# A change to a kernel

A Trainium2 kernel in Tile. Each change is traced through the code before it is run; then its result is given, and at the end why.

## The inputs

From the reference program:

~~~python
D_MODEL = 1024
BATCH = 1
SEQ = 256
DEPTH = 1
D_MIX = D_MODEL
D_CONV = D_MIX // 2
CONV_GROUPS = 8
D_GLA = D_MIX - D_CONV
GLA_HEADS = 4
HEAD_V = D_GLA // GLA_HEADS
HEAD_K = HEAD_V // 2
D_GLA_K = GLA_HEADS * HEAD_K
GATE_RANK = 16
GATE_NORMALIZER = 16.0
CHUNK = 64
D_FF = 2816
CONV_WIDTH = 3
EPS = 1e-6
SPLIT_SIZES = (D_CONV, D_CONV, D_CONV,
               D_GLA_K, D_GLA_K, D_GLA, D_GLA,
               GATE_RANK, GATE_RANK)
D_IN = sum(SPLIT_SIZES)
QBLK = 128
P_DIM = 256
MLA_HEADS = 8
Q_LORA = 256
KV_LORA = 128
NOPE_D = 64
ROPE_D = 32
V_D = 64
ROPE_THETA = 10000.0
ML_HEADS = 4
ML_HD = 128
ML_W = ML_HEADS * ML_HD
CONV_K = 4
MIX_W = MLA_HEADS * V_D + ML_W
IN_W = Q_LORA + KV_LORA + ROPE_D + ML_W + ML_W + ML_HEADS + ML_HEADS
N_GROUPS = 4
EXPERTS_PER_GROUP = 8
N_EXPERTS = N_GROUPS * EXPERTS_PER_GROUP
TOP_K = 2
D_EXPERT = 256
MOE_BLK = 128
_drawn_inputs = setup_inputs
def setup_inputs(seed=0):
    out = dict(first_inputs(seed))
    for name, value in second_inputs(seed + 1).items():
        if name != "x":
            out[name + "_2"] = value
    return out
def setup_inputs(seed=0):
    import zlib
    import numpy as np
    out = dict(_drawn_inputs(seed))
    spreads = {}
    factors = {'gate_bias_fwd': 2.871,
     'gate_bias_bwd': 2.804,
     'q_norm_g_2': 8.0,
     'kv_norm_g_2': 7.984,
     'conv_b_2': 3.882,
     'b_igate_2': 64.0,
     'mh_norm_g_2': 13.791,
     'ml_skip_2': 24.863,
     'b_router_group_2': 64.0,
     'b_router_expert_2': 42.057,
     'norm_ple_g_2': 64.0,
     'norm_ffn_g_2': 6.189}
    for name, (base, spread) in spreads.items():
        noise = np.random.default_rng([zlib.crc32(name.encode()), seed]).standard_normal(out[name].shape)
        drawn = base * np.exp(spread * noise) if base else spread * noise
        out[name] = jnp.asarray(drawn.astype(out[name].dtype))
    for name, factor in factors.items():
        out[name] = (out[name] * factor).astype(out[name].dtype)
    return out
~~~

## The kernel

This version passes the check below. Parts that the changes do not touch are left out, as marked.

~~~python
import math
from contextlib import ExitStack
import numpy as np
import concourse.bass as bass
import concourse.tile as tile
from concourse import mybir
FT = mybir.dt.float32
FR = mybir.dt.float32r
BF = mybir.dt.bfloat16
I32 = mybir.dt.int32
U32 = mybir.dt.uint32
AF = mybir.ActivationFunctionType
OP = mybir.AluOpType
AX = mybir.AxisListType
PSUM = bass.MemoryType.PSUM
T = 256
D = 1024
KT = 8
FF = 22
EPS = 1e-6
LAG = 2
COLS = {}
def _col_layout():
    at = 0
# ... lines 25 to 51 left out
    def activation(self, out, in_, func, **kw):
        name = self.SETS.get(func)
        if name:
            self.table(name)
        i = self.eng.activation(out, in_, func, **kw)
        if name:
            if self.load is not None:
                self.order(i.ins, self.load)
            self.users.append(i.ins)
        return i
class Kern:
    def __init__(self, ctx, tc, I, out, dump=None):
        self.ctx, self.tc, self.I, self.out, self.dump = ctx, tc, I, out, dump
        self.nc = tc.nc
        self.V, self.A, self.PE, self.SP, self.G = self.nc.vector, Act(tc), self.nc.tensor, self.nc.sync, self.nc.gpsimd
    def col(self, name, i=0, rows=slice(None)):
        at, n = COLS[name]
        return self.cols[rows, at + i:at + i + 1]
    def copy_r(self, out, in_, scale=1.0):
        self.A.activation(out, in_, AF.Copy, scale=scale)
    def split(self, hl, src, scale=None):
        if scale is None:
            self.A.activation(hl[:, 0], src, AF.Copy)
            self.V.tensor_tensor(hl[:, 1], src, hl[:, 0].bitcast(FT), op=OP.subtract)
        else:
            self.A.activation(hl[:, 0], src, AF.Copy, scale=scale)
            self.V.scalar_tensor_tensor(hl[:, 1], src, scale, hl[:, 0].bitcast(FT), op0=OP.mult, op1=OP.subtract)
    def mm3(self, ps, wH, wL, xH, xL, first, last):
        mm = self.PE.matmul
        mm(ps, wH, xH, start=first, stop=False, skip_group_check=True)
        mm(ps, wH, xL, start=False, stop=False, skip_group_check=True)
        mm(ps, wL, xH, start=False, stop=last, skip_group_check=True)
    def mm(self, ps, lhsT, rhs, first=True, last=True):
        self.PE.matmul(ps, lhsT, rhs, start=first, stop=last, skip_group_check=True)
    def rsqrt(self, out, src):
        self.A.activation(out, src, AF.Ln, bias=self.epsc[:, 0:1])
        self.A.activation(out, out, AF.Exp, scale=-0.5)
    def acc(self, name="acc"):
        return self.pp.tile([128, 512], FT, name=name, tag="acc", bufs=4)
    def bank(self, name="mm"):
        return self.pp.tile([128, 512], FT, name=name, tag="mm", bufs=4)
# ... lines 93 to 102 left out
    def _load(self):
        j = self.n_load
        if j < len(self.pages):
            src, n = self.pages[j]
# ... lines 107 to 110 left out
    def _prep(self):
        u = self.n_prep
        pg, i = self.where[u]
        while pg not in self.raw_t:
            self._load()
        hl = self.wring.tile([128, 2, 1024], FR, name="hl", tag="hl", bufs=self.hl_bufs)
# ... lines 117 to 132 left out
    def strips(self, extra=None, bank=None):
        bank = bank or self.bank
        ps = [bank(), bank()]
# ... lines 136 to 154 left out
    def run(self):
        tc, nc, ctx = self.tc, self.nc, self.ctx
        self.const = ctx.enter_context(tc.tile_pool(name="const", bufs=1))
# ... lines 158 to 164 left out
        self.lp = ctx.enter_context(tc.tile_pool(name="long", bufs=1, reuse_waits="tile"))
        with tc.tile_pool(name="b1", bufs=1) as self.b1:
# ... lines 167 to 171 left out
        if self.dump in ("x1", "x2"):
# ... lines 173 to 177 left out
    def consts(self):
        nc, V, A, G = self.nc, self.V, self.A, self.G
        c = self.const
        jp = self.bm.tile([128, 128], I32, name="jp")
        G.iota(jp, pattern=[[1, 128]], base=0, channel_multiplier=-1)
        self.ident = c.tile([128, 128], FT, name="ident")
        V.tensor_scalar(self.ident, jp, 0, None, op0=OP.is_equal)
        self.ident1 = self.bm.tile([128, 128], FT, name="ident1")
        V.tensor_scalar(self.ident1, self.ident, 1.0, None, op0=OP.add)
        self.upper = c.tile([128, 128], I32, name="upper")
        V.tensor_scalar(self.upper, jp, 0, None, op0=OP.is_gt)
        self.ones = c.tile([128, 128], FT, name="ones")
        G.memset(self.ones, 1.0)
        self.onesh = c.tile([128, 128], FT, name="onesh")
        G.memset(self.onesh, 1.0 / 128)
    def mixer(self, bm_cm):
        nc, V, A, G, PE, SP = self.nc, self.V, self.A, self.G, self.PE, self.SP
        I, b1, c, bm = self.I, self.b1, self.const, self.bm
        mm, mm3, col = self.mm, self.mm3, self.col
# ... lines 197 to 214 left out
        xHL = self.lp.tile([128, 2, KT, T], FR, name="xHL", tag="hlA")
# ... lines 216 to 218 left out
        for kt in range(KT):
# ... lines 220 to 226 left out
        for kt in range(0, KT, 2):
# ... lines 228 to 241 left out
        for kt in range(KT):
# ... lines 243 to 250 left out
        V.scalar_tensor_tensor(q, pq, 0.125, rb_b2, op0=OP.mult, op1=OP.mult)
        V.tensor_tensor(k, pk, rb_b2, op=OP.mult)
        V.tensor_tensor(rb2, rb, rb, op=OP.mult)
# ... lines 254 to 262 left out
        for s in range(4):
            src = ppre[s // 2][:, (s % 2) * T:(s % 2 + 1) * T]
            A.activation(e[:, s], src, AF.Abs, bias=col("gate_bias", s))
            V.tensor_scalar(mn[:, s], src, col("gate_bias", s), 0.0, op0=OP.add, op1=OP.min)
        A.activation(e, e, AF.Exp, scale=-1.0)
        A.activation(e, e, AF.Ln, bias=self.epsc[:, 1:2])
# ... lines 269 to 274 left out
        for d, m in ((0, 63), (1, 64)):
            sl = cum[:, 2 * d:2 * d + 2]
# ... lines 277 to 281 left out
        A.activation(en, cmf, AF.Exp, scale=-1.0 / 16)
        A.activation(ep, cmf, AF.Exp, scale=1.0 / 16)
        A.activation(fac, fac, AF.Exp, scale=1.0 / 16)
# ... lines 285 to 289 left out
        for u in range(4):
            hl = self.take().rearrange("p a (k m) -> p a k m", k=2)
# ... lines 292 to 305 left out
        ps = [[self.acc() for r in range(2)] for d in range(2)]
        at = bm.tile([128, 2, 2, 2, 128], FT, name="at")
# ... lines 308 to 328 left out
        for g, pg in enumerate(self.strips()):
# ... lines 330 to 358 left out
        pc, pv_ = self.strips()
        gcr, u0 = cvt("gcr"), cvt("u")
        V.tensor_tensor(gcr, pc, rb2_b2, op=OP.mult)
        V.tensor_tensor(u0, pv_, gcr, op=OP.mult)
        po = [self.acc(), self.acc()]
# ... lines 364 to 366 left out
        for g in range(2):
# ... lines 368 to 374 left out
            sl = slice(2 * g, 2 * g + 2)
# ... lines 376 to 383 left out
        pb, pc = self.strips()
        conv_out(0, u0, pb)
        gcr, u1 = cvt("gcr"), cvt("u")
        V.tensor_tensor(gcr, pc, rb2_b2, op=OP.mult)
        pv_, pb = self.strips()
        V.tensor_tensor(u1, pv_, gcr, op=OP.mult)
        conv_out(2, u1, pb)
        acc = [self.acc() for _ in range(4)]
        order = (0, 1, 4, 5, 6, 7, 2, 3)
        for n, kt in enumerate(order[:6]):
# ... lines 394 to 397 left out
        xHL = self.lp.tile([128, 2, KT, T], FR, name="xHL2", tag="hlA")
# ... lines 399 to 402 left out
    def boundary(self, acc, xT, g_post, g_next, xHL):
        V, A, b1, mm, col = self.V, self.A, self.b1, self.mm, self.col
        sq = b1.tile([128, KT, T], FT, name="sqy", tag="w8", bufs=3)
        y = b1.tile([128, KT, T], FT, name="yg", tag="w8", bufs=3)
        ps = self.bank()
# ... lines 408 to 418 left out
        for b in range(4):
            sl = slice(2 * b, 2 * b + 2)
# ... lines 421 to 427 left out
        ps = self.bank()
        for kt in range(KT):
            self.mm(ps[:, 0:T], self.onesD, self.sq[:, kt], kt == 0, kt == KT - 1)
        self.rsqrt(out, ps[:, 0:T])
    def feed_forward(self):
        V, A, b1, mm, col, tc = self.V, self.A, self.b1, self.mm, self.col, self.tc
        ff_cm = tc.tile_pool(name="ff", bufs=1, reuse_waits="tile")
        ff = ff_cm.__enter__()
        self.b2c_cm = tc.tile_pool(name="b2c", bufs=1, side="right", reuse_waits="tile")
        self.b2c = self.b2c_cm.__enter__()
        r2 = b1.tile([128, T], FT, name="rn", tag="rp", bufs=2)
        acc = [self.acc() for _ in range(4)]
        NG = FF // 2
        aHL = {}
        for n in range(NG + 1):
            if n < NG:
                pg = self.strips()
# ... lines 445 to 449 left out
                for h in range(2):
                    V.tensor_tensor(w[:, 2 * h:2 * h + 2], pg[h], rb, op=OP.mult)
                    for s in range(2):
                        j = 2 * h + s
                        i = h * FF + 2 * n + s
                        A.activation(u[:, j], w[:, j], AF.Copy, scale=col("conv_ffn", 44 + i))
                        V.scalar_tensor_tensor(u[:, j, 1:], w[:, j, :-1], col("conv_ffn", i), u[:, j, 1:], op0=OP.mult,
                                               op1=OP.add)
                        V.scalar_tensor_tensor(u[:, j, :-1], w[:, j, 1:], col("conv_ffn", 88 + i), u[:, j, :-1],
# ... lines 459 to 462 left out
                aHL[n] = ff.tile([128, 2, 2, T], FR, name="aHL", tag="aHL", bufs=3)
                self.split(aHL[n], u[:, 2:4])
            if n:
                a = aHL.pop(n - 1)
                if n == NG:
                    self.rows_product(acc, [self.take(), self.take()], [a[:, :, 0], a[:, :, 1]], False, True)
                    self.pump()
                else:
                    for j in range(2):
                        self.rows_product(acc, [self.take()], [a[:, :, j]], n == 1 and j == 0, False)
                        self.pump()
            if n == 2:
                self.consts2(ff)
            if n == 4:
# ... lines 477 to 483 stand in the diff
        ff_cm.__exit__(None, None, None)
        if self.dump == "x2":
            self.SP.dma_start(self.out, self.x2T)
    def bcast_rows(self, ap, n, rows=128):
        return bass.AP(tensor=ap.tensor, offset=ap.offset, ap=[[0, rows], [1, n]])
    def consts2(self, ff):
        V, A, G, SP, c, b2c, I, col = self.V, self.A, self.G, self.SP, self.const, self.b2c, self.I, self.col
        self.w_m = b2c.tile([128, 3, 4, 128], FT, name="w_m")
        SP.dma_start(self.w_m, I["w_m"])
        self.wr = c.tile([128, KT, 36], FT, name="wr")
# ... lines 494 to 501 stand in the diff
        pi_ = ff.tile([128, T], I32, name="pos_i", tag="cv", bufs=3)
        G.dma_start(pi_[r], self.bcast_rows(I["pos"], T, 64))
        cs = self.cs = b2c.tile([128, T], FT, name="cs")
        G.memset(cs[0:64], 1.0)
        ang = ff.tile([128, T], FT, name="ang", tag="cv", bufs=3)
        kk = ff.tile([128, T], FT, name="kk", tag="cv", bufs=3)
        V.tensor_copy(ang[r], pi_[r])
        V.tensor_scalar(ang[r], ang[r], col("rope", 0, r), None, op0=OP.mult)
        V.tensor_scalar(kk[r], ang[r], 1.0 / (2 * math.pi), col("rope", 1, r), op0=OP.mult, op1=OP.add)
        V.tensor_scalar(kk[r], kk[r], 12582912.0, None, op0=OP.add)
# ... lines 512 to 514 left out
        V.tensor_scalar(ang[r], ang[r], col("rope", 2, r), 3.1415925, op0=OP.add, op1=OP.min)
        V.tensor_scalar(ang[r], ang[r], -3.1415925, None, op0=OP.max)
        A.activation(cs[r], ang[r], AF.Sin)
        V.tensor_scalar(cs[r], cs[r], col("rope", 3, r), None, op0=OP.mult)
        tri = self.tri = b2c.tile([128, 384], FT, name="tri")
        G.memset(tri, 0.0)
        for a0 in (0, 256):
            G.affine_select(out=tri[:, a0:a0 + 128], in_=tri[:, a0:a0 + 128], pattern=[[1, 128]], base=0,
                            channel_multiplier=-1, compare_op=OP.is_ge, fill=1e30)
        sel = self.sel = b2c.tile([128, 4, 128], FT, name="sel")
        G.memset(sel, 1.0)
        G.affine_select(out=sel, in_=sel, pattern=[[-1, 4], [0, 128]], base=-32, channel_multiplier=1,
                        compare_op=OP.is_equal, fill=0.0)
        rep = self.rep = b2c.tile([128, 64], FT, name="rep")
        for i in range(2):
            for j in range(2):
                V.tensor_copy(rep[64 + 32 * i:96 + 32 * i, 32 * j:32 * j + 32], self.ident[0:32, 0:32])
        mrow = self.mrow = b2c.tile([128, 128], BF, name="mrow")
        mcol = self.mcol = b2c.tile([128, 2, 512], BF, name="mcol")
        G.memset(mrow, 0.0)
        G.memset(mrow[0:1, 0:64], 1.0)
        G.memset(mcol, 0.0)
        G.memset(mcol[0:1, 0].rearrange("p (a k) -> p a k", a=4)[:, :, 64:128], -1e30)
        G.memset(mcol[0:1, 1].rearrange("p (a k) -> p a k", a=2)[:, :, 192:256], -1e30)
        self.rows = b2c.tile([128, 3, T], FT, name="rows")
        G.memset(self.rows, 0.0)
    def block2(self):
        tc, nc, c = self.tc, self.nc, self.const
        V, A, G, PE, SP, I = self.V, self.A, self.G, self.PE, self.SP, self.I
        mm, mm3, col = self.mm, self.mm3, self.col
        lp = self.lp
        b2_cm = tc.tile_pool(name="b2", bufs=1, reuse_waits="tile")
        b2 = b2_cm.__enter__()
        x2T, r3, cs = self.x2T, self.r3, self.cs
# ... lines 549 to 567 left out
        V.tensor_tensor(fz[g], pmi[g, 0], r3[g], op=OP.mult)
# ... lines 569 to 571 left out
        A.activation(fe[g], fz[g], AF.Abs, bias=col("gate_if", 1, g))
        A.activation(fe[g], fe[g], AF.Exp, scale=-1.0)
        A.activation(fe[g], fe[g], AF.Ln, bias=self.epsc[g, 1:2])
# ... lines 575 to 580 left out
        A.activation(rr, rr, AF.Exp, scale=-0.5)
# ... lines 582 to 588 left out
        V.tensor_tensor_scan(out=bb[g], data0=fz[g], data1=fe[g], initial=0.0, op0=OP.add, op1=OP.subtract)
        V.scalar_tensor_tensor(rows[g, 0], iz[g], col("gate_if", 0, g), bb[g], op0=OP.add, op1=OP.subtract)
        V.tensor_tensor_scan(out=rows[g, 1], data0=rows[g, 0], data1=rows[g, 0], initial=0.0, op0=OP.max, op1=OP.max)
        V.tensor_tensor(iz[g], bb[g], rows[g, 1], op=OP.add)
        A.activation(rows[g, 2], iz[g], AF.Exp, scale=-1.0)
# ... lines 594 to 600 left out
        for b, ps in enumerate(self.strips(bank=self.acc)):
# ... lines 602 to 608 left out
        for b, ps in enumerate(self.strips(bank=self.acc)):
            V.tensor_tensor(sz[:, 2 * b:2 * b + 2], ps, r3b, op=OP.mult)
        A.activation(sz, sz, AF.Silu)
        hl = self.take()
# ... lines 613 to 625 left out
        for u in range(2):
            hl = self.take().rearrange("p a (h k m) -> p a h k m", h=4, k=2)
# ... lines 628 to 639 left out
        def soft(t, h0):
            n = 4 if t == 0 else 2
            ks = 128 * (t + 1)
# ... lines 643 to 657 left out
        def attend(hp, p0, p1):
            po = self.acc()
# ... lines 660 to 716 left out
        def ml_out(hp):
# ... lines 718 to 755 left out
            for i in range(2):
                h = 2 * hp + i
                V.scalar_tensor_tensor(o[:, i], ps[:, i * T:(i + 1) * T], col("mh_norm", h), xc[:, h], op0=OP.mult,
                                       op1=OP.add)
            V.tensor_tensor(o, o, sz[:, 2 * hp:2 * hp + 2], op=OP.mult)
            self.split(yHL[:, :, 4 + 2 * hp:6 + 2 * hp], o)
# ... lines 762 to 777 left out
        self.ring = self.ctx.enter_context(tc.tile_pool(name="ring", bufs=1, reuse_waits="tile"))
        self.load_pages(2 + self.NR)
        acc = [[self.acc() for n in range(2)] for t in range(2)]
        for t in range(2):
            for kt in range(KT):
                mm(acc[t][kt // 4][:, (kt % 4) * 128:(kt % 4 + 1) * 128], x2T[:, kt, t * 128:(t + 1) * 128], self.ident,
                   kt % 4 == 0, False)
        for kts in [(kt,) for kt in range(5)] + [(5, 6, 7)]:
            hls = [self.take() for _ in kts]
            for t in range(2):
                ts = slice(t * 128, (t + 1) * 128)
                for n in range(2):
                    ns = slice(n * 512, (n + 1) * 512)
                    for hl, kt in zip(hls, kts):
                        mm3(acc[t][n], yHL[:, 0, kt, ts], yHL[:, 1, kt, ts], hl[:, 0, ns], hl[:, 1, ns], False,
                            kt == KT - 1)
            self.pump()
        self.x3_ps = acc
        self.b2c_cm.__exit__(None, None, None)
        self.wring_cm.__exit__(None, None, None)
        if self.dump == "x3":
            x3 = c.tile([128, 2, D], FT, name="x3", tag="c8")
            for t in range(2):
                for n in range(2):
                    V.tensor_copy(x3[:, t, n * 512:(n + 1) * 512], acc[t][n])
# ... lines 803 to 815 stand in the diff
                self.page2 = self.lp.tile([128, 2, 2048], dt, name="pg2", tag="hlB")
            t = self.page2[:, j]
            if dt != self.page2.dtype:
# ... lines 819 to 826 stand in the diff
    def load_pages(self, n):
        while self.todo and self.n_page < n:
            e, j = self.todo.pop(0)
            self.epages[e, j] = self.page(self.I["we"][3 * e + j])
    def rsqrt_col(self, pool, out, x, n):
        V = self.V
        yi = pool.tile([128, n], I32, name="rs_i", tag="rs_i", bufs=2)
        t = pool.tile([128, n], FT, name="rs_t", tag="rs_t", bufs=2)
        V.tensor_scalar(yi, x.bitcast(I32), 1, None, op0=OP.logical_shift_right)
        V.tensor_scalar(yi, yi, -1, 0x5f3759df, op0=OP.mult, op1=OP.add)
        y = yi.bitcast(FT)
        for i in range(3):
            V.tensor_tensor(t, y, y, op=OP.mult)
            V.scalar_tensor_tensor(t, t, -0.5, x, op0=OP.mult, op1=OP.mult)
            V.scalar_tensor_tensor(out, t, 1.5, y, op0=OP.add, op1=OP.mult)
            y = out
    def moe(self):
        tc, nc, c, lp = self.tc, self.nc, self.const, self.lp
        V, A, G, PE, SP, I = self.V, self.A, self.G, self.PE, self.SP, self.I
        mm, mm3, col = self.mm, self.mm3, self.col
        ctx = self.ctx
# ... lines 848 to 854 stand in the diff
        G.iota(ie, pattern=[[256, 32]], base=0, channel_multiplier=0, allow_small_or_imprecise_dtypes=True)
        ig = mp.tile([128, 16], FT, name="ig")
        G.iota(ig, pattern=[[512, 16]], base=0, channel_multiplier=0, allow_small_or_imprecise_dtypes=True)
        rev = mp.tile([128, 8], FT, name="rev")
        G.iota(rev, pattern=[[-1, 8]], base=8, channel_multiplier=0, allow_small_or_imprecise_dtypes=True)
        upb = mp.tile([128, 128], BF, name="upb")
        V.tensor_copy(upb, self.upper)
        onb = mp.tile([128, 128], BF, name="onb")
        V.memset(onb, 1.0)
        x3 = c.tile([128, 2, D], FT, name="x3", tag="c8")
        hr = lp.tile([128, 2, 2, D], FR, name="hr", tag="hlA")
        ss = mp.tile([128, 4], FT, name="ss")
        xt = mp.tile([128, 2, KT, 128], FT, name="x3T", tag="xg", bufs=2)
        lg = mp.tile([128, 2, 36], FT, name="lg")
        r4 = mp.tile([128, 2], FT, name="r4")
        for t in range(2):
            for n in range(2):
                ps = self.x3_ps[t][n]
                ns = slice(n * 512, (n + 1) * 512)
                V.tensor_copy(x3[:, t, ns], ps)
                sqj = mp.tile([128, 512], FT, name="sqj", tag="gh", bufs=2)
                A.activation(sqj, ps, AF.Square, accum_out=ss[:, 2 * t + n:2 * t + n + 1])
            s1 = ss[:, 2 * t:2 * t + 1]
            V.tensor_tensor(s1, s1, ss[:, 2 * t + 1:2 * t + 2], op=OP.add)
            V.tensor_scalar(s1, s1, 1.0 / D, EPS, op0=OP.mult, op1=OP.add)
            for n in range(2):
                pt = self.bank()
                for k in range(4):
                    kt = 4 * n + k
                    PE.transpose(pt[:, k * 128:(k + 1) * 128], x3[:, t, kt * 128:(kt + 1) * 128], self.ident)
                A.activation(xt[:, t, 4 * n:4 * n + 4], pt.rearrange("p (k m) -> p k m", k=4), AF.Copy)
            A.activation(hr[:, 0, t], x3[:, t], AF.Copy)
            (V, G)[t].tensor_tensor(hr[:, 1, t], x3[:, t], hr[:, 0, t].bitcast(FT), op=OP.subtract)
            self.rsqrt_col(mp, r4[:, t:t + 1], s1, 1)
            pr = self.bank()
            for kt in range(KT):
                mm(pr[:, 0:36], xt[:, t, kt], self.wr[:, kt], kt == 0, kt == KT - 1)
            V.scalar_tensor_tensor(lg[:, t], pr[:, 0:36], r4[:, t:t + 1], self.br, op0=OP.mult, op1=OP.add)
        def first_max(src, n, name):
            m = mp.tile([128, 2], FT, name=name + "m")
            V.tensor_reduce(m, src, axis=AX.X, op=OP.max)
            eq = mp.tile([128, 2, n], FT, name=name + "e")
            V.tensor_tensor(eq, src, m[:, :, None].to_broadcast([128, 2, n]), op=OP.is_equal)
            V.tensor_tensor(eq, eq, rev[:, None, 0:n].to_broadcast([128, 2, n]), op=OP.mult)
            k = mp.tile([128, 2], FT, name=name + "k")
# ... lines 900 to 905 stand in the diff
        V.tensor_tensor(gd, gl, gm[:, :, None].to_broadcast([128, 2, 4]), op=OP.subtract)
        A.activation(gd, gd, AF.Exp)
        es = mp.tile([128, 2, 4, 8], FT, name="es")
        V.tensor_tensor(es, lg[:, :, 0:32].rearrange("p t (g e) -> p t g e", g=4),
                        go[:, :, :, None].to_broadcast([128, 2, 4, 8]), op=OP.mult)
# ... lines 911 to 917 left out
        for n, o in enumerate((o1, o2)):
# ... lines 919 to 921 left out
            oh.append(t_.rearrange("p t g e -> p t (g e)"))
        V.tensor_tensor(pk, oh[0], oh[1], op=OP.add)
        prk = self.bank()
# ... lines 925 to 931 left out
        mxi = mp.tile([128, 1], I32, name="mxi")
        V.tensor_copy(mxi, mxc)
        cw = mp.tile([128, 5, 2], FT, name="cw")
        p2 = mp.tile([128, 2], FT, name="p2")
        gs = mp.tile([128, 2], FT, name="gs")
        V.tensor_tensor(p2, m2, m1, op=OP.subtract)
        A.activation(p2, p2, AF.Exp)
        V.tensor_reduce(gs, gd, axis=AX.X, op=OP.add)
        V.scalar_tensor_tensor(gs, p2, 1.0, gs, op0=OP.add, op1=OP.mult)
        V.reciprocal(cw[:, 2], gs)
        V.tensor_tensor(cw[:, 3], cw[:, 2], p2, op=OP.mult)
        rk = mp.tile([128, 2, 32], FT, name="rk")
        V.tensor_tensor(rk, prk[:, 0:64].rearrange("p (t e) -> p t e", t=2), ie[:, None].to_broadcast([128, 2, 32]),
                        op=OP.add)
        for n in range(2):
            V.tensor_tensor(oh[n], oh[n], rk, op=OP.mult)
            V.tensor_reduce(cw[:, n], oh[n], axis=AX.X, op=OP.add)
# ... lines 949 to 954 stand in the diff
        def gather_prep(b):
            gh = mp.tile([128, 2, T], FR, name="gh", tag="gh", bufs=2)
            for t in range(2):
                for j in range(2):
                    g = 2 * b + j
                    o = gh[:, t, j * 128:(j + 1) * 128]
                    V.tensor_scalar(o, ic, cg[:, 0, t, g:g + 1], None, op0=OP.is_equal)
                    V.scalar_tensor_tensor(o, ic, cg[:, 1, t, g:g + 1], o.bitcast(FT), op0=OP.is_equal, op1=OP.add)
            xgs[b] = (gh, mp.tile([128, KT, T], FT, name="xg", tag="xg", bufs=2))
        def gather(b, k2):
            gh, xg = xgs[b]
            ps = self.bank()
            for k in range(2):
                kt = 2 * k2 + k
                ks = slice(kt * 128, (kt + 1) * 128)
                for t in range(2):
                    for s in range(2):
                        mm(ps[:, k * T:(k + 1) * T], hr[:, s, t, ks], gh[:, t], t + s == 0, t + s == 2)
                if k:
                    A.activation(xg[:, kt], ps[:, k * T:(k + 1) * T], AF.Copy, scale=col("g_moe", kt))
                else:
                    V.tensor_scalar(xg[:, kt], ps[:, k * T:(k + 1) * T], col("g_moe", kt), None, op0=OP.mult)
        def scatter_prep(g):
            gt = mp.tile([128, T], FR, name="gt", tag="gt", bufs=2)
            ws = mp.tile([128, 4], FT, name="wsl", tag="wsl", bufs=3)
# ... lines 980 to 986 stand in the diff
            V.tensor_tensor(ws[:, 2:3], ws[:, 0:1], ws[:, 1:2], op=OP.add)
            V.scalar_tensor_tensor(jk, gt.bitcast(FT), 1.0, rowb[:, 4], op0=OP.mult, op1=OP.mult, accum_out=ws[:, 3:4])
            gts[g] = (gt, ws[:, 2:3], ws[:, 3:4])
        ys = {}
        def up(g):
            xg = xgs[g // 2][1]
            ps = self.bank()
            for kt in range(KT):
                for e in range(2):
# ... lines 996 to 1002 stand in the diff
        def act_t(a):
# ... lines 1004 to 1010 stand in the diff
            gt, ws = gts[g][:2]
            yh = mp.tile([128, 2, D], FR, name="yh", tag="yh", bufs=1)
            for n in range(2):
                ps = self.bank()
                ns = slice(n * 512, (n + 1) * 512)
                for f in range(2):
                    for e in range(2):
                        w = pages[2 * g + e, 2].rearrange("p (f n) -> p f n", f=2)
                        mm(ps[64 * e:64 * e + 64], at[:, f, 64 * e:64 * e + 64], w[:, f, ns], f == 0, f == 1)
                A.activation(yh[:, 0, ns], ps, AF.Copy, scale=ws)
                V.scalar_tensor_tensor(yh[:, 1, ns], ps, ws, yh[:, 0, ns].bitcast(FT), op0=OP.mult, op1=OP.subtract)
            ys[g] = yh
        def scatter(g):
            gt, yh = gts.pop(g)[0], ys.pop(g)
# ... lines 1025 to 1036 stand in the diff
            ps = self.bank()
# ... lines 1038 to 1044 stand in the diff
        scatter_prep(0)
        for g in range(16):
            b = g // 2 + 1
            if g % 2 == 0 and b < 8:
                gather_prep(b)
            a = up(g)
            if g:
                scatter(g - 1)
            if b < 8:
                gather(b, 2 * (g % 2))
            at = act_t(a)
            if b < 8:
                gather(b, 2 * (g % 2) + 1)
# ... lines 1058 to 1081 stand in the diff
            t = slice(h * 128, (h + 1) * 128)
            for n in range(2):
                ns = slice(n * 512, (n + 1) * 512)
                ps = self.bank()
# ... lines 1086 to 1108 stand in the diff
                    V.scalar_tensor_tensor(gh[:, t], ids[:, 0:2 * NS], cw[:, 1, t:t + 1], gh[:, t].bitcast(FT),
                                           op0=OP.is_equal, op1=OP.add)
                xg = mp.tile([128, KT, 2 * NS], FT, name="xgo", tag="xg", bufs=2)
                for kt in range(KT):
                    ps = self.bank()
                    ks = slice(kt * 128, (kt + 1) * 128)
                    for t in range(2):
# ... lines 1116 to 1129 stand in the diff
                    V.scalar_tensor_tensor(gt[0:NS], rowb[0:NS, 1], pid, gt[0:NS].bitcast(FT), op0=OP.is_equal, op1=OP.add)
                    for n in range(2):
                        V.scalar_tensor_tensor(jk[0:NS], rowb[0:NS, n], pid, rowb[0:NS, 2 + n], op0=OP.is_equal,
                                               op1=OP.mult, accum_out=ws[0:NS, n:n + 1])
# ... lines 1134 to 1146 stand in the diff
                        ns = slice(n * 512, (n + 1) * 512)
                        ps = self.bank()
                        for f in range(2):
                            w = pg[2].rearrange("p (f n) -> p f n", f=2)
                            mm(ps[0:NS], at[:, f], w[:, f, ns], f == 0, f == 1)
                        A.activation(yh[0:NS, 0, ns], ps[0:NS], AF.Copy, scale=ws[0:NS, 2:3])
                        V.scalar_tensor_tensor(yh[0:NS, 1, ns], ps[0:NS], ws[0:NS, 2:3], yh[0:NS, 0, ns].bitcast(FT),
                                               op0=OP.mult, op1=OP.subtract)
                    for t in range(2):
# ... lines 1156 to 1218 stand in the diff
def _unit(a):
    return np.ascontiguousarray(a).reshape(128, 1024)
def _pages(units):
    assert len(units) % 2 == 0
    u = np.stack(units).reshape(len(units) // 2, 2, 128, 1024).transpose(0, 2, 1, 3)
    return np.ascontiguousarray(u).reshape(len(units) // 2, 128, 2048)
def layout(x):
    f = np.float32
    g = {k: np.asarray(v) for k, v in x.items()}
    A = {}
    A["xT"] = np.ascontiguousarray(g["x"][0].T.reshape(8, 128, T).transpose(1, 0, 2))
    cols = np.zeros((128, NCOL), f)
    def put(name, a):
        at, n = COLS[name]
        a = np.asarray(a, f)
        cols[:a.shape[1], at:at + n] = a.reshape(n, -1).T
# ... lines 1235 to 1250 left out
    put("g_ple", g["norm_ple_g_2"].reshape(8, 128))
    at = COLS["gate_if"][0]
    cols[32:36, at] = g["b_igate_2"][0]
    cols[32:36, at + 1] = g["b_fgate_2"][0]
    at = COLS["rope"][0]
    inv = (f(1) / np.power(f(10000.0), np.arange(0, 32, 2, dtype=f) / f(32))).astype(f)
    cols[64:128, at] = np.tile(inv, 4)
    cols[64:96, at + 1] = 0.25
    cols[64:96, at + 2] = math.pi / 2
    cols[64:96, at + 3] = 1.0
    cols[96:112, at + 3] = -1.0
    cols[112:128, at + 3] = 1.0
    at = COLS["slot"][0]
# ... lines 1264 to 1285 left out
    for kt in (0, 1, 4, 5, 6, 7, 2, 3):
# ... lines 1287 to 1321 left out
    wr = np.concatenate([g["w_router_expert_2"][0], g["w_router_group_2"][0]], 1)
# ... lines 1323 to 1346 left out
~~~

## The check

Each version is built for the chip and then run in the instruction-level simulator with its race detector on. The run must end, and the outputs must be finite and agree with the reference within bounds. A version can fail by a data race, a semaphore race, a deadlock, NaN or inf, wrong values, a read of memory that it has not written, or a refusal by the build. The simulator fills memory that was never written with NaN and refuses most reads of bytes that still belong to an earlier tile. Tile gives a tile its slot at its first write; tiles of one tag take their slots in the order in which the code first writes them, while other ready work may be reordered; a deadlock over slots is found when the kernel is built. The race detector takes semaphore waits and drains, with what follows from them, as order. Queue order serves between TensorE's matmuls and transposes, except in the row-tile case below; on another engine it does not order a compute instruction's write after an earlier compute instruction's read, whatever the distance. It also counts as data races, when nothing orders them, two engines on one PSUM bank and 32-partition quadrant, reads included; two matmuls from different row tiles of one tiling mode into one bank and quadrant; and two Pool instructions in which different Q7 cores both read or both write the same 16 partitions, the cores being counted from each operand's start partition. A wait on an engine's compute instruction covers its earlier compute instructions. Most reads of SBUF or PSUM bytes last written under another tensor's name are refused, padding included.

## Change 1, to the kernel above

~~~diff
--- before.py
+++ after.py
@@ -477,7 +477,7 @@
                 self.page_init()
                 self.wple = self.page(self.I["w_ple"][0])
                 self.load_pages(2)
-        self.r3 = self.const.tile([128, T], FT, name="r3")
+        self.r3 = self.b2c.tile([128, T], FT, name="r3")
         self.x2T = self.xT
         xHL = self.lp.tile([128, 2, KT, T], FR, name="x2HL", tag="hlA")
         self.boundary(acc, self.xT, "g_ffn_post", "g_mix2", xHL)
@@ -494,8 +494,6 @@
         SP.dma_start(self.wr, I["w_r"])
         self.br = c.tile([128, 36], FT, name="br")
         SP.dma_start(self.br, self.bcast_rows(I["b_r"], 36))
-        self.pT = c.tile([128, 2, T], FT, name="pT")
-        SP.dma_start(self.pT, I["pT"])
         at = COLS["g_moe"][0]
         V.tensor_tensor(self.wr, self.wr, self.cols[:, at:at + KT, None].to_broadcast([128, KT, 36]), op=OP.mult)
         r = slice(64, 128)
@@ -803,13 +801,13 @@
             SP.dma_start(self.out, x3)
             return
         self.moe()
-    NR, NX = 11, 2
+    NR, NX = 11, 3
     def page_init(self):
         self.n_page = 0
         self.todo = [(2 * g + e, j) for g in range(16) for j in range(3) for e in range(2)]
         self.epages = {}
     def page(self, src, dt=FT):
-        j = self.n_page % (2 + self.NR + self.NX)
+        j = self.n_page % (3 + self.NR + self.NX)
         self.n_page += 1
         if j < 2:
             if j == 0:
@@ -819,8 +817,10 @@
                 t = t.bitcast(dt)
         elif j < 2 + self.NR:
             t = self.ring.tile([128, 2048], dt, name="pg", tag=f"pg{j}")
+        elif j < 2 + self.NR + self.NX:
+            t = self.mp.tile([128, 2048], dt, name="px", tag=f"px{j}")
         else:
-            t = self.mp.tile([128, 2048], dt, name="px", tag="px", bufs=self.NX)
+            t = self.const.tile([128, 2048], dt, name="pc", tag="c8")
         if src is not None:
             self.SP.dma_start(t, src)
         return t
@@ -848,7 +848,8 @@
         mp = self.mp = ctx.enter_context(tc.tile_pool(name="moe", bufs=1, side="right", reuse_waits="tile"))
         pages, load_pages = self.epages, self.load_pages
         load_pages(2 + self.NR + self.NX)
-        ic = mp.tile([128, 128], FT, name="ic")
+        pT = mp.tile([128, 2, T], FT, name="pT", tag="gh", bufs=2)
+        ic = c.tile([128, 128], FT, name="ic", tag="onesh")
         G.iota(ic.rearrange("p (e r) -> p e r", e=2), pattern=[[256, 2], [1, 64]], base=0, channel_multiplier=0,
                allow_small_or_imprecise_dtypes=True)
         ie = mp.tile([128, 32], FT, name="ie")
@@ -900,6 +901,8 @@
             V.tensor_reduce(k, eq, axis=AX.X, op=OP.max)
             V.tensor_tensor(eq, eq, k[:, :, None].to_broadcast([128, 2, n]), op=OP.is_equal)
             return m, eq
+        A.dma_start(pT, I["pT"])
+        load_pages(3 + self.NR + self.NX)
         gl = lg[:, :, 32:36]
         gm, go = first_max(gl, 4, "g")
         gd = mp.tile([128, 2, 4], FT, name="gd")
@@ -949,6 +952,8 @@
         cg = mp.tile([128, 2, 2, 16], FT, name="cg")
         V.tensor_tensor(cg, cw[:, 0:2, :, None].to_broadcast([128, 2, 2, 16]),
                         ig[:, None, None].to_broadcast([128, 2, 2, 16]), op=OP.subtract)
+        identR = c.tile([128, 128], FR, name="identR", tag="upper")
+        V.tensor_copy(identR, self.ident)
         acc = [[self.acc() for n in range(2)] for t in range(2)]
         xgs = {}
         gts = {}
@@ -980,7 +985,7 @@
             pid = col("slot", g)
             V.tensor_scalar(gt, rowb[:, 0], pid, None, op0=OP.is_equal)
             V.scalar_tensor_tensor(gt, rowb[:, 1], pid, gt.bitcast(FT), op0=OP.is_equal, op1=OP.add)
-            jk = mp.tile([128, T], FT, name="jk", tag="jk", bufs=2)
+            jk = mp.tile([128, T], FT, name="jk", tag="jkk")
             for n in range(2):
                 V.scalar_tensor_tensor(jk, rowb[:, n], pid, rowb[:, 2 + n], op0=OP.is_equal, op1=OP.mult,
                                        accum_out=ws[:, n:n + 1])
@@ -996,7 +1001,7 @@
                     w = pages[2 * g + e, kt // 4].rearrange("p (k n) -> p k n", k=4)
                     s0 = (g % 2) * 128 + 64 * e
                     mm(ps[64 * e:64 * e + 64], xg[:, kt, s0:s0 + 64], w[:, kt % 4], kt == 0, kt == KT - 1)
-            a = mp.tile([128, T], FT, name="ea", tag="ea", bufs=2)
+            a = mp.tile([128, T], FT, name="ea", tag="ea")
             A.activation(a, ps[:, 0:T], AF.Silu, scale=gts[g][2])
             V.scalar_tensor_tensor(a, ps[:, T:2 * T], gts[g][2], a, op0=OP.mult, op1=OP.mult)
             return a
@@ -1004,7 +1009,7 @@
             ps = self.bank()
             for f in range(2):
                 PE.transpose(ps[:, f * 128:(f + 1) * 128], a[:, f * 128:(f + 1) * 128], self.ident)
-            at = mp.tile([128, 2, 128], FT, name="eat", tag="eat", bufs=2)
+            at = mp.tile([128, 2, 128], FT, name="eat", tag="eat")
             V.tensor_copy(at, ps[:, 0:T].rearrange("p (f s) -> p f s", f=2))
             return at
         def down(g, at):
@@ -1025,12 +1030,16 @@
             for t in range(2):
                 for n in range(2):
                     for s in range(2):
-                        mm(acc[t][n], gt[:, t * 128:(t + 1) * 128], yh[:, s, n * 512:(n + 1) * 512],
-                           g == 0 and s == 0, g == 15 and s == 1)
+                        mm(acc[t][n], gt[:, t * 128:(t + 1) * 128], yh[:, s, n * 512:(n + 1) * 512], False,
+                           g == 15 and s == 1)
         gather_prep(0)
         for k2 in range(4):
             gather(0, k2)
-        self.ple()
+        for t in range(2):
+            for n in range(2):
+                for s in range(2):
+                    mm(acc[t][n], identR, hr[:, s, t, n * 512:(n + 1) * 512], s == 0, False)
+        self.ple(pT)
         rowb = mp.tile([128, 5, T], FT, name="rowb", tag="rowb")
         V.tensor_copy(cw[:, 4], r4)
         for n2 in range(3):
@@ -1038,7 +1047,7 @@
             nn = 2 if n2 < 2 else 1
             for n in range(nn):
                 for t in range(2):
-                    dg = mp.tile([128, 128], FT, name="dg", tag="dg", bufs=3)
+                    dg = mp.tile([128, 128], FT, name="dg", tag="dg", bufs=2)
                     V.tensor_scalar(dg, self.ident, cw[:, 2 * n2 + n, t:t + 1], None, op0=OP.mult)
                     mm(ps[:, n * T + t * 128:n * T + (t + 1) * 128], self.ones, dg)
             A.activation(rowb[:, 2 * n2:2 * n2 + nn], ps[:, 0:nn * T].rearrange("p (a t) -> p a t", a=nn), AF.Copy)
@@ -1058,24 +1067,18 @@
             down(g, at)
             if g < 15:
                 scatter_prep(g + 1)
-            load_pages(1 + 6 * g + 6 + 2 + self.NR + self.NX)
+            if g == 11:
+                self.overflow(acc, hr, cw, rowb, mxi)
+            load_pages(1 + 6 * g + 6 + 3 + self.NR + self.NX + (3 if g >= 11 else 0))
+        wpg = [self.page(I["wpg"][j]) for j in range(4)]
         scatter(15)
-        wpg = [self.page(I["wpg"][j]) for j in range(4)]
-        for t in range(2):
-            for n in range(2):
-                sl = x3[:, t, n * 512:(n + 1) * 512]
-                V.tensor_tensor(sl, acc[t][n], sl, op=OP.add)
-        self.overflow(x3, hr, cw, rowb, mxi)
-        if self.dump == "x4":
-            SP.dma_start(self.out, x3)
-            return
-        self.tail(x3, wpg)
-    def ple(self):
+        self.tail(acc, wpg)
+    def ple(self, pT):
         mp = self.mp
         w = [mp.tile([128, 2, 1024], FR, name="wpl", tag="xg", bufs=2), mp.tile([128, 2, 1024], FR, name="wpl", tag="yh")]
         pHL = mp.tile([128, 2, 2, T], FR, name="pHL", tag="rowb")
         self.pl = mp.tile([128, 2, D], FT, name="pl")
-        for hl, src in ((pHL, self.pT), (w[0], self.wple[:, 0:1024]), (w[1], self.wple[:, 1024:2048])):
+        for hl, src in ((pHL, pT), (w[0], self.wple[:, 0:1024]), (w[1], self.wple[:, 1024:2048])):
             self.A.activation(hl[:, 0], src, AF.Copy)
             self.G.tensor_tensor(hl[:, 1], src, hl[:, 0].bitcast(FT), op=OP.subtract)
         for h in range(2):
@@ -1086,23 +1089,21 @@
                 for kt in range(2):
                     self.mm3(ps, pHL[:, 0, kt, t], pHL[:, 1, kt, t], w[kt][:, 0, ns], w[kt][:, 1, ns], kt == 0, kt == 1)
                 self.A.activation(self.pl[:, h, ns], ps, AF.Copy, scale=0.5)
-    def overflow(self, x4, hr, cw, rowb, mxi):
+    def overflow(self, acc, hr, cw, rowb, mxi):
         tc, nc, mp = self.tc, self.nc, self.mp
         V, A, G, PE, SP, I = self.V, self.A, self.G, self.PE, self.SP, self.I
         mm, col = self.mm, self.col
         NS = 96
         most = nc.values_load(mxi[0:1, 0:1], min_val=0, max_val=T)
+        pg = [self.page(None) for _ in range(3)]
         with tc.If(most > 64):
-            ids = mp.tile([128, 2 * NS + 2], FT, name="ids")
+            ids = self.const.tile([128, 2 * NS + 2], FT, name="ids", tag="wr")
             G.iota(ids[:, 0:2 * NS], pattern=[[1, 2 * NS]], base=64, channel_multiplier=0,
                    allow_small_or_imprecise_dtypes=True)
             G.iota(ids[:, 2 * NS:], pattern=[[NS, 2]], base=64, channel_multiplier=1, allow_small_or_imprecise_dtypes=True)
             with tc.For_i(0, 32, 1) as e:
-                pg = []
                 for j in range(3):
-                    t = self.ring.tile([128, 2048], FT, name="po", tag=f"pg{2 + j}")
-                    SP.dma_start(t, I["we"][bass.ds(e * 3 + j, 1)].rearrange("o p n -> p (o n)"))
-                    pg.append(t)
+                    SP.dma_start(pg[j], I["we"][bass.ds(e * 3 + j, 1)].rearrange("o p n -> p (o n)"))
                 gh = mp.tile([128, 2, 2 * NS], FR, name="gho", tag="gh", bufs=2)
                 for t in range(2):
                     V.tensor_scalar(gh[:, t], ids[:, 0:2 * NS], cw[:, 0, t:t + 1], None, op0=OP.is_equal)
@@ -1116,14 +1117,13 @@
                         for s in range(2):
                             mm(ps[:, 0:2 * NS], hr[:, s, t, ks], gh[:, t], t + s == 0, t + s == 2)
                     V.tensor_scalar(xg[:, kt], ps[:, 0:2 * NS], col("g_moe", kt), None, op0=OP.mult)
-                acc = [[self.acc() for n in range(2)] for t in range(2)]
                 for q in range(2):
                     ps = self.bank()
                     for kt in range(KT):
                         w = pg[kt // 4].rearrange("p (k n) -> p k n", k=4)
                         mm(ps[0:NS], xg[:, kt, q * NS:(q + 1) * NS], w[:, kt % 4], kt == 0, kt == KT - 1)
                     gt = mp.tile([128, T], FR, name="gto", tag="gt", bufs=2)
-                    jk = mp.tile([128, T], FT, name="jko", tag="jk", bufs=2)
+                    jk = mp.tile([128, T], FT, name="jko", tag="jkk")
                     ws = mp.tile([128, 4], FT, name="wso", tag="wsl", bufs=3)
                     pid = ids[0:NS, 2 * NS + q:2 * NS + q + 1]
                     V.tensor_scalar(gt[0:NS], rowb[0:NS, 0], pid, None, op0=OP.is_equal)
@@ -1134,13 +1134,13 @@
                     V.tensor_tensor(ws[0:NS, 2:3], ws[0:NS, 0:1], ws[0:NS, 1:2], op=OP.add)
                     V.scalar_tensor_tensor(jk[0:NS], gt[0:NS].bitcast(FT), 1.0, rowb[0:NS, 4], op0=OP.mult, op1=OP.mult,
                                            accum_out=ws[0:NS, 3:4])
-                    a = mp.tile([128, T], FT, name="eao", tag="ea", bufs=2)
+                    a = mp.tile([128, T], FT, name="eao", tag="ea")
                     A.activation(a[0:NS], ps[0:NS, 0:T], AF.Silu, scale=ws[0:NS, 3:4])
                     V.scalar_tensor_tensor(a[0:NS], ps[0:NS, T:2 * T], ws[0:NS, 3:4], a[0:NS], op0=OP.mult, op1=OP.mult)
                     pt = self.bank()
                     for f in range(2):
                         PE.transpose(pt[:, f * NS:(f + 1) * NS], a[0:NS, f * 128:(f + 1) * 128], self.ident[0:NS, 0:NS])
-                    at = mp.tile([128, 2, NS], FT, name="eato", tag="eat", bufs=2)
+                    at = mp.tile([128, 2, NS], FT, name="eato", tag="eat")
                     V.tensor_copy(at, pt[:, 0:2 * NS].rearrange("p (f s) -> p f s", f=2))
                     yh = mp.tile([128, 2, D], FR, name="yho", tag="yh", bufs=1)
                     for n in range(2):
@@ -1156,63 +1156,67 @@
                         for n in range(2):
                             for s in range(2):
                                 mm(acc[t][n], gt[0:NS, t * 128:(t + 1) * 128], yh[0:NS, s, n * 512:(n + 1) * 512],
-                                   q == 0 and s == 0, q == 1 and s == 1)
-                for t in range(2):
-                    for n in range(2):
-                        sl = x4[:, t, n * 512:(n + 1) * 512]
-                        V.tensor_tensor(sl, acc[t][n], sl, op=OP.add)
+                                   False, False)
                 V.tensor_scalar(ids, ids, 256.0, None, op0=OP.add)
-    def tail(self, x4, wpg):
-        tc, nc, c, lp, mp = self.tc, self.nc, self.const, self.lp, self.mp
-        V, A, G, PE, SP, I = self.V, self.A, self.G, self.PE, self.SP, self.I
-        mm, mm3, col = self.mm, self.mm3, self.col
+    def tail(self, acc, wpg):
+        lp, mp = self.lp, self.mp
+        V, A, PE, SP, I = self.V, self.A, self.PE, self.SP, self.I
         gf = mp.tile([128, D], FT, name="gf", tag="xg", bufs=2)
         SP.dma_start(gf, self.bcast_rows(I["g_final"], D))
         hls = []
         for kt in range(KT):
             hl = self.page(None, FR).rearrange("p (a n) -> p a n", a=2)
-            self.split(hl, wpg[kt // 2][:, (kt % 2) * 1024:(kt % 2 + 1) * 1024])
+            self.split(hl, wpg[kt // 2][:, (kt % 2) * 1024:(kt % 2 + 1) * 1024], self.col("g_ple", kt))
             hls.append(hl)
-        sqj = mp.tile([128, D], FT, name="sqk", tag="xg", bufs=2)
-        ss = mp.tile([128, 2], FT, name="ss5")
+        x4 = self.page(None).rearrange("p (t n) -> p t n", t=2)
+        if self.dump == "x4":
+            for t in range(2):
+                for n in range(2):
+                    V.tensor_copy(x4[:, t, n * 512:(n + 1) * 512], acc[t][n])
+            SP.dma_start(self.out, x4)
+            return
+        xHL = lp.tile([128, 2, 2, KT * 128], FR, name="x4HL", tag="hlA")
+        sqj = mp.tile([128, 512], FT, name="sqk", tag="gh", bufs=2)
+        ss = mp.tile([128, 4], FT, name="ss5")
         r5 = mp.tile([128, 2], FT, name="r5")
         for t in range(2):
-            A.activation(sqj, x4[:, t], AF.Square, accum_out=ss[:, t:t + 1])
-        V.tensor_scalar(ss, ss, 1.0 / D, EPS, op0=OP.mult, op1=OP.add)
-        self.rsqrt_col(mp, r5, ss, 2)
-        V.tensor_scalar(r5, r5, 0.5, None, op0=OP.mult)
-        xHL = lp.tile([128, 2, KT, T], FR, name="x4HL", tag="hlA")
-        for k2 in range(4):
-            ps = self.bank()
-            for k in range(2):
-                kt = 2 * k2 + k
-                for t in range(2):
-                    PE.transpose(ps[:, k * T + t * 128:k * T + (t + 1) * 128], x4[:, t, kt * 128:(kt + 1) * 128],
-                                 self.ident)
-                self.split(xHL[:, :, kt], ps[:, k * T:(k + 1) * T], col("g_ple", kt))
+            for n in range(2):
+                ns = slice(n * 512, (n + 1) * 512)
+                V.tensor_copy(x4[:, t, ns], acc[t][n])
+                A.activation(sqj, acc[t][n], AF.Square, accum_out=ss[:, 2 * t + n:2 * t + n + 1])
+                ps = self.bank()
+                for k in range(4):
+                    kt = 4 * n + k
+                    PE.transpose(ps[:, k * 128:(k + 1) * 128], x4[:, t, kt * 128:(kt + 1) * 128], self.ident)
+                self.split(xHL[:, :, t, ns], ps)
+            s1 = ss[:, 2 * t:2 * t + 1]
+            V.tensor_tensor(s1, s1, ss[:, 2 * t + 1:2 * t + 2], op=OP.add)
+            V.tensor_scalar(s1, s1, 4.0 / D, 4 * EPS, op0=OP.mult, op1=OP.add)
+            self.rsqrt_col(mp, r5[:, t:t + 1], s1, 1)
         out = mp.tile([128, 2, D], FT, name="fo", tag="yh")
-        th = mp.tile([128, 2, 512], FT, name="th", tag="rowb")
         s6 = mp.tile([128, 4], FT, name="s6")
         r6 = mp.tile([128, 2], FT, name="r6")
         for t in range(2):
-            ts = slice(t * 128, (t + 1) * 128)
-            acc = [self.acc(), self.acc()]
-            for kt in range(KT):
-                for n in range(2):
-                    ns = slice(n * 512, (n + 1) * 512)
-                    mm3(acc[n], xHL[:, 0, kt, ts], xHL[:, 1, kt, ts], hls[kt][:, 0, ns], hls[kt][:, 1, ns], kt == 0,
-                        kt == KT - 1)
             for n in range(2):
                 ns = slice(n * 512, (n + 1) * 512)
-                A.activation(th[:, n], acc[n], AF.Tanh, scale=r5[:, t:t + 1])
-                V.scalar_tensor_tensor(th[:, n], th[:, n], 1.0, self.pl[:, t, ns], op0=OP.add, op1=OP.mult)
-                V.tensor_tensor(x4[:, t, ns], x4[:, t, ns], th[:, n], op=OP.add)
-                A.activation(sqj[:, ns], x4[:, t, ns], AF.Square, accum_out=s6[:, 2 * t + n:2 * t + n + 1])
-            V.tensor_tensor(ss[:, t:t + 1], s6[:, 2 * t:2 * t + 1], s6[:, 2 * t + 1:2 * t + 2], op=OP.add)
-            V.tensor_scalar(ss[:, t:t + 1], ss[:, t:t + 1], 1.0 / D, EPS, op0=OP.mult, op1=OP.add)
-            self.rsqrt_col(mp, r6[:, t:t + 1], ss[:, t:t + 1], 1)
-            V.scalar_tensor_tensor(out[:, t], x4[:, t], r6[:, t:t + 1], gf, op0=OP.mult, op1=OP.mult)
-            SP.dma_start(self.out[:, t], out[:, t])
+                ps = self.bank()
+                for kt in range(KT):
+                    ks = slice(kt * 128, (kt + 1) * 128)
+                    self.mm3(ps, xHL[:, 0, t, ks], xHL[:, 1, t, ks], hls[kt][:, 0, ns], hls[kt][:, 1, ns], kt == 0,
+                             kt == KT - 1)
+                th = mp.tile([128, 512], FT, name="th", tag="gh", bufs=2)
+                A.activation(th, ps, AF.Tanh, scale=r5[:, t:t + 1])
+                V.scalar_tensor_tensor(th, th, 1.0, self.pl[:, t, ns], op0=OP.add, op1=OP.mult)
+                V.tensor_tensor(x4[:, t, ns], x4[:, t, ns], th, op=OP.add)
+                A.activation(th, x4[:, t, ns], AF.Square, accum_out=s6[:, 2 * t + n:2 * t + n + 1])
+            s1 = s6[:, 2 * t:2 * t + 1]
+            V.tensor_tensor(s1, s1, s6[:, 2 * t + 1:2 * t + 2], op=OP.add)
+            V.tensor_scalar(s1, s1, 1.0 / D, EPS, op0=OP.mult, op1=OP.add)
+            self.rsqrt_col(mp, r6[:, t:t + 1], s1, 1)
+            for n in range(2):
+                ns = slice(n * 512, (n + 1) * 512)
+                V.scalar_tensor_tensor(out[:, t, ns], x4[:, t, ns], r6[:, t:t + 1], gf[:, ns], op0=OP.mult, op1=OP.mult)
+                SP.dma_start(self.out[:, t, ns], out[:, t, ns])
 def _strip(w, cols):
     k = w.shape[0] // 128
     return w[:, cols].reshape(k, 128, -1).transpose(1, 0, 2)
~~~

### Trace

1. Hunks in order.
 - `r3` moves from `const` to `b2c`.
 - `pT` leaves `const`, together with its load in `consts2`.
 - `NX` becomes 3 and the page modulus 3+11+3 = 17; j 13..15 use tags `px13`..`px15`, and j 16 uses `const` tag `c8`.
 - `moe`: `pT` in tag `gh`, `ic` in `const` tag `onesh`.
 - `A.dma_start(pT, ...)` and a 17th page load.
 - `identR` in tag `upper`.
 - `jk`, `ea` and `eat` drop to one buffer (`jkk` a new tag), `dg` to two.
 - `scatter` no longer starts its group; four banks `acc` are opened by identity matmuls on `hr`.
 - `overflow` moves from after the loop to the end of trip g = 11, takes `acc` and three blank pages, and puts `ids` in tag `wr`.
 - Page targets gain 3 from g = 11; `wpg` is fetched before `scatter(15)`.
 - `tail` reads `acc`, scales the weights by `g_ple`, and rebuilds x4 in a page.

2. `r3`. `self.b2c` is entered at the head of `feed_forward` and left by `self.b2c_cm.__exit__` after the block2 output product. The printed reads, such as `V.tensor_tensor(fz[g], pmi[g, 0], r3[g], ...)`, lie inside that span. No printed read follows it, so this closes.

3. `pT` in `gh`. Bytes: 2·256·4 = 2048, the same as a `gh` tile of 2·256·4. First writes in the tag run: four `sqj`, then `pT`, then the `gh` of batch 0. `gather_prep(0)` needs a slot while `pT` holds the other, and the fourth `sqj` has no later reader. `ple(pT)` reads `pT` before `gather_prep(1)` at g = 0 needs its slot. This closes. Whether the wrapper `Act` forwards `dma_start` lies in left-out lines 25 to 51; the forecast does not rest on it.

4. `ic`, `identR`, `ids`. Sizes: `ic` 512 B over `onesh` 512 B, `identR` 512 B over `upper` 512 B, `ids` 194·4 = 776 B over `wr` 8·36·4 = 1152 B. The printed last read of `upper` is `V.tensor_copy(upb, self.upper)`, and of `wr` the router matmul; both come before the new writes. All three are written in full before use, `ids` by two iotas over columns 0..191 and 192..193.

5. Group flags on `acc`. The identity matmuls run `s == 0` as start, one per bank, over 512 columns and 128 partitions. All later ones have `False`. The Trainium skill's PSUM page says a matmul without `first_mm` adds where the bit is set, and the whole bank is set by the first. `hr` high plus low gives x3, so the residual is carried correctly. The overflow matmuls use `False, False`, so they also add.

6. Page rotation before overflow. `wple` has index 0 and expert pages 1..96. At the end of trip g the target is 1+6g+6+17; g = 0 gives 24, so the highest index, 23, replaces 6, already used. g = 10 gives 84, so index 83 replaces 66, the last page of g = 10. The `c8` page, index 16, waits for x3; the printed reads of x3 are the copies, transposes and splits before `load_pages(3 + self.NR + self.NX)`. This closes.

7. Pages at g = 11. `page(None)` three times gives indices 84, 85, 86, hence j = 16, 0, 1, over old pages 67, 68, 69. These belong to g = 11 (67..72), whose `up` and `down` are already written. The target is then 1+66+6+17+3 = 93, so index 92 replaces 75, which g = 12 still reads. Does that load lock? It comes after the If, and `up(12)` needs only pages 73..76, loaded before. The load merely waits for `up(12)` or `down(12)`. At g = 12, target 99, index 98 replaces 81 in the same way. This closes as a wait.

8. Slots of the compute tags inside `overflow` at g = 11. The order in trip 11 is `up(11)`, `scatter(10)`, `gather(6, 2)`, `act_t`, `gather(6, 3)`, `down(11, at)`, `scatter_prep(12)`, then `self.overflow(acc, hr, cw, rowb, mxi)`.
 - `xg`, two buffers: batch 5 is finished and batch 6 is live, so `xgo` has a slot.
 - `gh`: batch 6 is gathered by the end of trip 11, so `gho` has a slot.
 - `ea`, `eat`, `jkk`: their readers precede `overflow`.
 - `yh`, one buffer: `down(11)` ends with `ys[g] = yh`. Its reader is `gt, yh = gts.pop(g)[0], ys.pop(g)` in `scatter(11)`, called by `if g: scatter(g - 1)` in trip 12, after `overflow`.
 - `gt`, two buffers: the tiles of g = 11 (for `scatter(11)`) and of g = 12 (from `scatter_prep(12)`) are both live.

9. Can `yho` obtain its slot? `yh = mp.tile([128, 2, D], FR, name="yho", tag="yh", bufs=1)` is written inside the If. The single slot belongs to the tile of g = 11, which is freed only when all its accessors are done, the matmuls of `scatter(11)` among them. `gto` meets the same thing earlier in the body: two slots, both held by tiles whose readers are `scatter(11)` and `scatter(12)`.

10. Could `scatter(11)` be moved ahead of the If? Its matmuls write `acc[t][n]`. The overflow body writes the same four banks first in code order with `mm(acc[t][n], gt[0:NS, ...], yh[0:NS, s, ...], False, False)`, and the dependence of a later write on an earlier one keeps that order. An If block is also scheduled as one unit, so outside work cannot be interleaved into it. The chain closes: `yho` waits for `scatter(11)`, `scatter(11)` follows the overflow matmuls, and those read `yho`. In the earlier form `overflow` came after `scatter(15)`, with no `gt` or `yh` tile outstanding.

11. Does the runtime condition `most > 64` save it? No: slots are given while the kernel is built, whether or not the branch is taken. The cycle is there on every schedule.

12. Remaining places. In `tail`, `wpg` has indices 100..103, the eight `hl` pages 104..111 and x4 112; 17 slots hold all 13. `gf` takes an `xg` slot and `out` takes `yh` after `scatter(15)`. r5 uses 4/D and 4·EPS, so the rsqrt is half the former one, matching the removed 0.5; `g_ple` indexes the contraction rows of the weights, so scaling there is equivalent. `xHL[:, 0, t, ks]` holds the transposed x4 for row block t. `th` goes through `gh` with two buffers. Nothing fails here.

13. Weighing: the one certain fault is the slot cycle over `gt` and `yh` at the overflow call placed between `down(11)` and `scatter(11)`. It should be met at build as a deadlock, first at `gto` (two live `gt` tiles) or equally at `yho`. The unseen `Act.dma_start` is the only earlier possibility, and nothing printed supports a failure there.

Verdict before the run: it deadlocks (chance of passing: 6 in 100).

### Result

The version deadlocked.

~~~text
DeadlockException: Deadlock detected!
Tile gto_6137 (needed by I-6055, BassTileConditionalBlock from kernel.py::1099) is waiting for a slot of tag 'gt' of pool 'moe' (bufs=2); all of that tag's slots are held by gt_5939, gt_6030.
Tile pg_6225 (needed by I-6226, InstDMACopy from kernel.py::825) is waiting for a slot of tag 'pg5' of pool 'ring' (bufs=1); all of that tag's slots are held by pg_5849.
Tile pg_6227 (needed by I-6228, InstDMACopy from kernel.py::825) is waiting for a slot of tag 'pg6' of pool 'ring' (bufs=1); all of that tag's slots are held by pg_5851.
Tile pg_6229 (needed by I-6230, InstDMACopy from kernel.py::825) is waiting for a slot of tag 'pg7' of pool 'ring' (bufs=1); all of that tag's slots are held by pg_5853.
Tile pg_6320 (needed by I-6321, InstDMACopy from kernel.py::825) is waiting for a slot of tag 'pg8' of pool 'ring' (bufs=1); all of that tag's slots are held by pg_5855.
Tile pg_6322 (needed by I-6323, InstDMACopy from kernel.py::825) is waiting for a slot of tag 'pg9' of pool 'ring' (bufs=1); all of that tag's slots are held by pg_5857.
Tile pg_6324 (needed by I-6325, InstDMACopy from kernel.py::825) is waiting for a slot of tag 'pg10' of pool 'ring' (bufs=1); all of that tag's slots are held by pg_5948.
Tile pg_6326 (needed by I-6327, InstDMACopy from kernel.py::825) is waiting for a slot of tag 'pg11' of pool 'ring' (bufs=1); all of that tag's slots are held by pg_5950.
Tile pg_6328 (needed by I-6329, InstDMACopy from kernel.py::825) is waiting for a slot of tag 'pg12' of pool 'ring' (bufs=1); all of that tag's slots are held by pg_5952.
Tile px_6330 (needed by I-6331, InstDMACopy from kernel.py::825) is waiting for a slot of tag 'px13' of pool 'moe' (bufs=1); all of that tag's slots are held by px_5954.
Tile px_6411 (needed by I-6412, InstDMACopy from kernel.py::825) is waiting for a slot of tag 'px14' of pool 'moe' (bufs=1); all of that tag's slots are held by px_5956.
[cut]
~~~

## Why change 1 failed

Another version passed the same check. Against the failing version:

~~~diff
--- before.py
+++ after.py
@@ -848,7 +848,6 @@
         mp = self.mp = ctx.enter_context(tc.tile_pool(name="moe", bufs=1, side="right", reuse_waits="tile"))
         pages, load_pages = self.epages, self.load_pages
         load_pages(2 + self.NR + self.NX)
-        pT = mp.tile([128, 2, T], FT, name="pT", tag="gh", bufs=2)
         ic = c.tile([128, 128], FT, name="ic", tag="onesh")
         G.iota(ic.rearrange("p (e r) -> p e r", e=2), pattern=[[256, 2], [1, 64]], base=0, channel_multiplier=0,
                allow_small_or_imprecise_dtypes=True)
@@ -901,6 +900,7 @@
             V.tensor_reduce(k, eq, axis=AX.X, op=OP.max)
             V.tensor_tensor(eq, eq, k[:, :, None].to_broadcast([128, 2, n]), op=OP.is_equal)
             return m, eq
+        pT = mp.tile([128, 2, T], FT, name="pT", tag="gh", bufs=2)
         A.dma_start(pT, I["pT"])
         load_pages(3 + self.NR + self.NX)
         gl = lg[:, :, 32:36]
@@ -1057,7 +1057,7 @@
             if g % 2 == 0 and b < 8:
                 gather_prep(b)
             a = up(g)
-            if g:
+            if g and g != 12:
                 scatter(g - 1)
             if b < 8:
                 gather(b, 2 * (g % 2))
@@ -1065,10 +1065,11 @@
             if b < 8:
                 gather(b, 2 * (g % 2) + 1)
             down(g, at)
+            if g == 11:
+                scatter(11)
+                self.overflow(acc, hr, cw, rowb, mxi)
             if g < 15:
                 scatter_prep(g + 1)
-            if g == 11:
-                self.overflow(acc, hr, cw, rowb, mxi)
             load_pages(1 + 6 * g + 6 + 3 + self.NR + self.NX + (3 if g >= 11 else 0))
         wpg = [self.page(I["wpg"][j]) for j in range(4)]
         scatter(15)
~~~

The rule comes from the setting and the message: slots of a tag are handed out in the code's first-write order, and a tag with all slots held must wait until all accessors of a holder are done.

At the end of trip 11, `scatter_prep(g + 1)` and then `if g == 11: self.overflow(acc, hr, cw, rowb, mxi)` run, but `scatter(11)` is only written in trip 12 (`scatter(g - 1)`). Both `gt` slots are therefore held: most likely gt_5939 is the tile of g = 11 and gt_6030 that of g = 12, awaiting `scatter(11)` and `scatter(12)`. `gto_6137`, inside the conditional block I-6055, needs a third slot. `scatter(11)` accumulates into the same `acc` banks that the block writes first, so it cannot precede the block. The cycle closes.

The `pg` and `px` lines are consequences. Index 90 is `pg5` and replaces page 73, which the matmuls of `up(12)` read; they are likely stuck behind the block because their bank follows the block's `self.bank()` tiles in the order of tag `mm`. The message does not say so.

The repair writes `scatter(11)` before `overflow`, defers `scatter_prep(12)` until after it, and skips the duplicate with `if g and g != 12`. At the block no `gt` or `yh` tile is outstanding, so this cures the cycle. In the kernel before the change, `overflow` followed `scatter(15)`.

On a chip. The build stops while the instructions are being ordered, so no program exists and nothing reaches a chip.

The trace in hindsight. Steps 8 to 11 decided it: two live `gt` tiles, one live `yh`, and `scatter(11)` held behind the block by `acc`. The result confirms the `gt` half by name. The `yho` wait follows from the code, but the printed part of the message does not name it.

Step 6 is false in "`wple` has index 0 and expert pages 1..96": the three blank pages take indices 84 to 86, so expert pages have 1 to 83 and 87 to 99, which step 12's 100..103 for `wpg` already needs.

Step 3 left `A.dma_start` to left-out lines, and step 2 rests on printed reads of `r3` only. The passing version retains both, which settles those doubts for the simulator.

To carry over. When a call that takes tiles of shared tags moves into a software-pipelined loop, count the live tiles of each tag at that point, and check whether their last readers are written later and depend on the moved block.
